# A change to a kernel

A Trainium2 kernel in raw Bass. Each change is traced through the code before it is run; then its result is given, and at the end why.

## The inputs

From the reference program:

~~~python
D_MODEL = 1024
BATCH = 1
SEQ = 512
DEPTH = 4
N_MIXERS = 3
N_HEADS = 16
HEAD_DIM = 64
Q_DIM = N_HEADS * HEAD_DIM
N_KV_HEADS = 4
GQA_GROUP = N_HEADS // N_KV_HEADS
WINDOW = 128
BLOCK = 128
GMLP_WIDTH = D_MODEL
GMLP_CHUNK = 128
GMLP_GROUPS = 8
GMLP_GROUP_DIM = GMLP_WIDTH // GMLP_GROUPS
KV_RANK = 128
IDX_HEADS = 8
IDX_DIM = 64
TOPK_MAX = 256
REL_BUCKETS = 32
REL_MAX_DIST = 128
D_FF = 2816
CONV_WIDTH = 3
EPS = 1e-6
SWA_IN = (N_HEADS + 2 * N_KV_HEADS) * HEAD_DIM
DSA_SPLITS = (Q_DIM, Q_DIM + KV_RANK, Q_DIM + KV_RANK + IDX_HEADS * IDX_DIM, Q_DIM + KV_RANK + IDX_HEADS * IDX_DIM + IDX_DIM)
DSA_IN = DSA_SPLITS[3] + IDX_HEADS
kernel_name = 'hybrid_swa_gmlp_dsa_convffn'
~~~

The reference program's inputs, by name, type and shape:

~~~text
x: float32 [1, 512, 1024]
rel_bias: float32 [32, 16]
l0_norm_pre_mix: float32 [1024]
l0_norm_post_mix: float32 [1024]
l0_attn_w_in: float32 [1024, 1536]
l0_attn_sinks: float32 [16]
l0_attn_w_out: float32 [1024, 1024]
l0_norm_pre_ffn: float32 [1024]
l0_norm_post_ffn: float32 [1024]
l0_ffn_w_up: float32 [1024, 5632]
l0_ffn_conv_w: float32 [3, 5632]
l0_ffn_conv_b: float32 [5632]
l0_ffn_w_down: float32 [2816, 1024]
l1_norm_pre_mix: float32 [1024]
l1_norm_post_mix: float32 [1024]
l1_gmlp_w_in: float32 [1024, 2048]
l1_gmlp_ln_g: float32 [1024]
l1_gmlp_ln_b: float32 [1024]
l1_gmlp_w_s: float32 [8, 128, 128]
l1_gmlp_b_s: float32 [8, 128]
l1_gmlp_w_out: float32 [1024, 1024]
l1_norm_pre_ffn: float32 [1024]
l1_norm_post_ffn: float32 [1024]
l1_ffn_w_up: float32 [1024, 5632]
l1_ffn_conv_w: float32 [3, 5632]
l1_ffn_conv_b: float32 [5632]
l1_ffn_w_down: float32 [2816, 1024]
l2_norm_pre_mix: float32 [1024]
l2_norm_post_mix: float32 [1024]
l2_dsa_w_in: float32 [1024, 1736]
l2_dsa_kv_norm: float32 [128]
l2_dsa_kidx_norm: float32 [64]
l2_dsa_w_uk: float32 [128, 16, 64]
l2_dsa_w_uv: float32 [128, 16, 64]
l2_dsa_w_out: float32 [1024, 1024]
l2_norm_pre_ffn: float32 [1024]
l2_norm_post_ffn: float32 [1024]
l2_ffn_w_up: float32 [1024, 5632]
l2_ffn_conv_w: float32 [3, 5632]
l2_ffn_conv_b: float32 [5632]
l2_ffn_w_down: float32 [2816, 1024]
l3_norm_pre_mix: float32 [1024]
l3_norm_post_mix: float32 [1024]
l3_attn_w_in: float32 [1024, 1536]
l3_attn_sinks: float32 [16]
l3_attn_w_out: float32 [1024, 1024]
l3_norm_pre_ffn: float32 [1024]
l3_norm_post_ffn: float32 [1024]
l3_ffn_w_up: float32 [1024, 5632]
l3_ffn_conv_w: float32 [3, 5632]
l3_ffn_conv_b: float32 [5632]
l3_ffn_w_down: float32 [2816, 1024]
~~~

## The kernel

This version passes the check below. Parts that the changes do not touch are left out, as marked.

~~~python
import math
from contextlib import ExitStack
import numpy as np
import concourse.bass as bass
from concourse import mybir
P = 128
D = 1024
SEQ = 512
DEPTH = 4
KT = D // P
TT = SEQ // P
HEADS = 16
HD = 64
KV_HEADS = 4
PAIRS = HEADS // 2
FF = 2816
FFT = FF // P
GROUPS = 8
IDX_HEADS = 8
TOPK = 128
BUCKETS = 32
MAX_DIST = 128
EPS = 1e-6
RING = 4
RAW = 2
AHEAD = RING
KINDS = [i % 3 for i in range(DEPTH)]
IN_SLABS = {0: 12, 1: 16, 2: 16}
OUT_SLABS = D // P
UP_SLABS = 2 * FFT
LAYER_SLABS = [IN_SLABS[k] + OUT_SLABS + UP_SLABS + FFT for k in KINDS]
BASE = [sum(LAYER_SLABS[:i]) for i in range(DEPTH)]
SLABS = sum(LAYER_SLABS)
UNITS = PAIRS * TT
ATT = {0: 0, 2: 1, 3: 2}
MASKED = -1.0e30
FUTURE = -1.0e38
TAKEN = -3.0e38
REV = 384
# ... lines 40 to 47 left out
def build(nc, slabs, x_in, gains, conv, sinks, rel_bias, onehot, wsT, ln_g, ln_b, b_s, kv_g, kidx_g, out):
    f32, f32r, bf16 = mybir.dt.float32, mybir.dt.float32r, mybir.dt.bfloat16
    ALU = mybir.AluOpType
    ACT = mybir.ActivationFunctionType
    AX = mybir.AxisListType
    bias_dram = nc.dram_tensor("bias_dram", [P, HEADS, 2 * P], f32, kind="Internal").ap()
    bias_rows = nc.dram_tensor("bias_rows", [HEADS, REV], f32, kind="Internal").ap()
    with ExitStack() as ctx:
        def sb(name, shape, dt=f32):
            return ctx.enter_context(nc.sbuf_tensor(name, shape, dt))
        def sem(name):
            return ctx.enter_context(nc.semaphore(name))
        raw = sb("raw", [P, RAW, D])
        w_hi = sb("w_hi", [P, RING, D], f32r)
        w_lo = sb("w_lo", [P, RING, D], f32r)
        x = sb("x", [P, TT, D])
        h_hi = sb("h_hi", [P, KT, SEQ], f32r)
        h_lo = sb("h_lo", [P, KT, SEQ], f32r)
        act = sb("act", [P, 24, SEQ])
        a_hi = sb("a_hi", [P, 2, SEQ], f32r)
        a_lo = sb("a_lo", [P, 2, SEQ], f32r)
        vbuf = sb("vbuf", [P, TT, D])
        work = sb("work", [P, 4, D])
# ... lines 71 to 77 left out
        ident = sb("ident", [P, P])
# ... lines 79 to 100 left out
        ps = ctx.enter_context(nc.psum_tensor("ps", [P, 8, SEQ], f32))
        raw_in = [sem(f"raw_in{r}") for r in range(RAW)]
        hi_made = sem("hi_made")
        lo_made = sem("lo_made")
        w_used = sem("w_used")
# ... lines 106 to 119 left out
        m_done = sem("m_done")
        post_ss = sem("post_ss")
# ... lines 122 to 126 left out
        pre_ss = sem("pre_ss")
# ... lines 128 to 130 left out
        xn_made = sem("xn_made")
        xn_T = sem("xn_T")
# ... lines 133 to 139 left out
        a_hi_made = sem("a_hi_made")
        a_made = sem("a_made")
# ... lines 142 to 191 left out
        K_AT, Q_AT, QI_AT, SC_AT, KI_AT = 8, 16, 0, 4, 7
        WS = act[:, 8:10, :].rearrange("p a (g t) -> p (a g) t", t=P)
        LNG = act[:, 10:12, :]
        LNB = act[:, 12:14, :]
        BS = act[:, 14:16, :].rearrange("p a (g t) -> p (a g) t", t=P)
        U_AT = 16
        EXTRA = 5
        def two(ap):
            return ap.rearrange("p (a b) -> p a b", a=2)
        def toks(t):
            return slice(t * P, (t + 1) * P)
        def lagged(i, j, lag):
            j -= lag
            if j < 0:
                if isinstance(i, int) and i == 0:
                    return None
                return i - 1, j + 2 * TT
            return i, j
        def unit_no(a, i, j):
            return 2 * TT * i + (UNITS * a + j)
        def keys(kind, b):
            return list(range(b + 1)) if kind == 2 else [t for t in (b - 1, b) if t >= 0]
        def score_banks(kind, par):
            if kind == 0:
                return two(ps[:, 2 * par, :])
            return ps[:, 2 * par:2 * par + 2, :]
        def unit_places(b):
            return [(work[:, row, off:off + 2 * keys_] if b != 1 else g_pre[:, more:more + 2 * keys_])
                    .rearrange("p (e c) -> p e c", e=2)
                    for row, more in (((0, 0), (2, SEQ)) if b == 3 else ((1, 0), (3, SEQ)))
                    for off, keys_ in [(6 * P if b == 0 else 0, (b + 1) * P)]]
        def out_bank(kind, par):
            return 2 * par + 1 if kind == 0 else 6
        def outT_bank(kind, j):
            return 6 + j // TT if kind == 0 else 7
        BODIES = PAIRS // 2
        O_LAG = {0: 2 + 2, 2: 4}
        T_LAG = {0: 2, 2: 3}
        block = ctx.enter_context(nc.Block())
        @block.sync
        def _(sp):
            for r in range(RAW):
                sp.dma_start(raw[:, r, :], slabs[r]).then_inc(raw_in[r], 16)
            with sp.Fori(1, SLABS // RAW) as i:
                for r in range(RAW):
                    sp.wait_ge(lo_made, RAW * i + (r - RAW + 1))
                    sp.dma_start(raw[:, r, :], slabs[RAW * i + r]).then_inc(raw_in[r], 16)
            sp.wait_ge(out_done, 16 * TT)
        @block.gpsimd
        def _(pool):
            pool.memset(ident[:, :], 0.0).then_inc(consts_made, 1)
            pool.memset(ident16[:, :], 0.0).then_inc(consts_made, 1)
            pool.wait_ge(consts_made, 2)
            for m in (ident, ident16):
                pool.affine_select(out=m[:, :], in_=m[:, :], compare_op=ALU.not_equal, fill=1.0, base=0,
                                   pattern=[[-1, P]], channel_multiplier=1).then_inc(consts_made, 1)
            def mask_bias(a, kind):
                pool.wait_ge(bias_in, 16 * (a + 1))
                cur = bias[:, :, P:2 * P]
                pool.affine_select(out=cur, in_=cur, compare_op=ALU.is_ge, fill=MASKED, base=0,
                                   pattern=[[0, HEADS], [-1, P]], channel_multiplier=1).then_inc(bias_ready, 1)
                prev = bias[:, :, 0:P]
                if kind == 0:
                    pool.wait_ge(bias_ready, BIAS_READY[a] - 1)
                    pool.affine_select(out=prev, in_=prev, compare_op=ALU.is_gt, fill=MASKED, base=0,
                                       pattern=[[0, HEADS], [1, P]], channel_multiplier=-1).then_inc(bias_ready, 1)
            def stage_queries(a):
                pool.wait_ge(halves_made, 1)
                pool.wait_ge(q_ev, PAIRS * (a + 1))
                def body(i, first):
                    for j in range(2 * TT):
                        b = j % TT
                        if not (first and j < TT):
                            pool.wait_ge(s_done, unit_no(a, i, j) - TT + 1)
                        pool.wait_ge(halves_made, 1)
                        pool.tensor_tensor(q_stage[:, b, :, :],
                                           act[:, 2 * i + (Q_AT + j // TT), toks(b)].unsqueeze(1).to_broadcast([P, 2, P]),
                                           halves[:, :, :], ALU.mult).then_inc(q_staged, 1)
                body(0, True)
                with pool.Fori(1, BODIES) as i:
                    body(i, False)
            for L, kind in enumerate(KINDS):
                if kind == 1:
                    pool.wait_ge(layer_in, 64)
                    pool.affine_select(out=WS, in_=WS, compare_op=ALU.is_ge, fill=0.0, base=0,
                                       pattern=[[0, GROUPS], [1, P]], channel_multiplier=-1).then_inc(ws_masked, 1)
                else:
                    mask_bias(ATT[L], kind)
                if kind == 2:
                    for b in range(1, TT):
                        pool.wait_ge(isc_sum, IDX_HEADS * b)
                        last = act[:, SC_AT + b - 1, toks(b)]
                        pool.affine_select(out=last, in_=last, compare_op=ALU.is_ge, fill=FUTURE, base=0,
                                           pattern=[[-1, P]], channel_multiplier=1).then_inc(isc_causal, 1)
                if kind != 1:
                    stage_queries(ATT[L])
        @block.scalar
        def _(sc):
            def split_hi(c, i=0):
                if isinstance(i, int) and c + 4 * i >= SLABS:
                    return
                sc.wait_ge(raw_in[c % RAW], 32 * i + 16 * (c // RAW + 1))
                if not (isinstance(i, int) and c + 4 * i < RING):
                    sc.wait_ge(w_used, 4 * i + (c - RING + 1))
                sc.activation(w_hi[:, c % RING, :], raw[:, c % RAW, :], ACT.Copy).then_inc(hi_made, 1)
            def load_gains(k, post=True, pre=True):
                if k > 0 and post:
                    sc.wait_ge(xn_made, TT * k)
                    sc.dma_start(g_post[:, :], gains[2 * k - 1].partition_broadcast(P)).then_inc(gains_in, 16)
                if k < 2 * DEPTH and pre:
                    sc.dma_start(g_pre[:, :], gains[2 * k].partition_broadcast(P)).then_inc(gains_in, 16)
# ... lines 303 to 313 left out
            def load_bias():
                sc.dma_start(bias[:, :, :], bias_dram).then_inc(bias_in, 16)
            def norms(k, n):
                post, pre = k > 0, k < 2 * DEPTH
                def sq_post(t):
                    if t < TT - 1:
                        sc.wait_ge(m_done, (TT - 1) * (k - 1) + t + 1)
                    else:
                        sc.wait_ge(w_used, n)
                    if t == 2 and pre:
                        sc.wait_ge(pre_ss, TT * k + 2)
                    elif t > 0:
                        sc.wait_ge(post_ss, TT * (k - 1) + t)
                    sc.activation(two(work[:, 1, :]), ps[:, 2 * t:2 * t + 2, :], ACT.Square,
                                  accum_out=ss[:, t:t + 1]).then_inc(post_ss, 1)
                def root_post(t):
                    sc.wait_ge(post_ms, TT * (k - 1) + t + 1)
                    sc.activation(rt[:, t:t + 1], ms[:, t:t + 1], ACT.Sqrt).then_inc(post_rt, 1)
                def sq_pre(t):
                    if post:
                        sc.wait_ge(x_new, TT * (k - 1) + t + 1)
                    else:
                        sc.wait_ge(x_loaded[t], 16)
                    if post and t in (0, 2):
                        sc.wait_ge(post_ss, TT * (k - 1) + t + 2)
                    elif t > 0:
                        sc.wait_ge(pre_ss, TT * k + t)
                    sc.activation(work[:, 1, :], x[:, t, :], ACT.Square,
                                  accum_out=ss[:, 4 + t:5 + t]).then_inc(pre_ss, 1)
                def root_pre(t):
                    sc.wait_ge(pre_ms, TT * k + t + 1)
                    sc.activation(rt[:, 4 + t:5 + t], ms[:, 4 + t:5 + t], ACT.Sqrt).then_inc(pre_rt, 1)
                def hi(t):
                    sc.wait_ge(xn_T, TT * k + t + 1)
                    sc.activation(h_hi[:, :, toks(t)], ps[:, 2 * t:2 * t + 2, :].rearrange(
                        "p a (k t) -> p (a k) t", t=P), ACT.Copy).then_inc(h_hi_made, 1)
                def store(t):
                    sc.wait_ge(x_new, TT * (k - 1) + t + 1)
                    sc.dma_start(out[0, toks(t), :], x[:, t, :]).then_inc(out_done, 16)
                for t in (0, 2):
                    if post:
                        sq_post(t)
                        sq_post(t + 1)
                    if pre and t == 2:
                        hi(0)
                        hi(1)
                    if post:
                        root_post(t)
                    if post and t == 0:
                        root_post(1)
                    if pre:
                        sq_pre(t)
                    if pre and t == 2:
                        split_hi(n + 2)
                    if pre:
                        root_pre(t)
                    if pre and t == 2:
                        split_hi(n + 3)
                    if post and t == 2:
                        root_post(3)
                        if pre:
                            hi(2)
                    if pre:
                        sq_pre(t + 1)
                        root_pre(t + 1)
                    if not pre:
                        store(t)
                        store(t + 1)
                if pre:
                    if not post:
                        hi(2)
                    hi(3)
            def down(n0, tiles, ready, r0, first=False):
                def a_part(c, i=0):
                    sc.wait_ge(ready, 4 * i + (r0 + c + 1))
                    if not (isinstance(i, int) and 4 * i + c < 2):
                        sc.wait_ge(w_used, 4 * i + (n0 + c - 1))
                    sc.wait_ge(consts_in, 16 * EXTRA)
                    sc.activation(a_hi[:, c % 2, :], act[:, 4 * i + c, :], ACT.Copy).then_inc(a_hi_made, 1)
                if first:
                    a_part(0)
                    a_part(1)
                    return
                loops = (tiles - 2) // 4 if n0 + tiles < SLABS else (tiles - AHEAD) // 4
                if loops < 2:
                    loops = 0
                if loops:
                    with sc.Fori(0, loops) as i:
                        for j in range(4):
                            a_part(j + 2, i)
                            split_hi(n0 + j + AHEAD, i)
                for c in range(4 * loops, tiles - 2):
                    a_part(c + 2)
                    split_hi(n0 + c + AHEAD)
            def attention(L):
                a, kind = ATT[L], KINDS[L]
                def evac_pT(i, j):
                    u, b = unit_no(a, i, j), j % TT
                    pT = unit_places(b)[1]
                    w = len(keys(kind, b)) * P
                    sc.wait_ge(pT_done, u + 1)
                    if not (isinstance(i, int) and i == 0 and j < TT):
                        sc.wait_ge(o_done, u - TT + 1)
                    sc.activation(pT[:, :, 0:w], ps[:, 4:6, 0:w], ACT.Copy).then_inc(pT_ev, 1)
                def exps(i, j):
                    u, b = unit_no(a, i, j), j % TT
                    scores = unit_places(b)[0]
                    w = len(keys(kind, b)) * P
                    sc.wait_ge(sm_ready, u + 1)
                    for e in range(2):
                        s = scores[:, e, 0:w]
                        last = sc.activation(s, s, ACT.Exp, bias=negm[:, b, e:e + 1],
                                             accum_out=den[:, b, e:e + 1])
                    if kind == 0:
                        last = sc.activation(es[:, b, :], es_in[:, b, :], ACT.Exp)
                    last.then_inc(p_made, 1)
                def evac_oT(i, j):
                    u = unit_no(a, i, j)
                    sc.wait_ge(oT_done, u + 1)
                    sc.wait_ge(consts_in, 16 * EXTRA)
                    sc.activation(act[:, 2 * i + j // TT, :], ps[:, outT_bank(kind, j), :], ACT.Copy).then_inc(oT_ev, 1)
                lag = T_LAG[kind]
                def step(i, j, fresh=True):
                    if (v := lagged(i, j, O_LAG[kind] + 2)) and v[1] % TT == TT - 1:
                        evac_oT(*v)
                    if (v := lagged(i, j, lag)) and (fresh or j < lag):
                        evac_pT(*v)
                    if fresh:
                        exps(i, j)
                for j in range(2 * TT):
                    step(0, j)
                with sc.Fori(1, BODIES) as i:
                    for j in range(2 * TT):
                        step(i, j)
                down(BASE[L] + IN_SLABS[kind], OUT_SLABS, oT_ev, PAIRS * a, first=True)
                for j in range(O_LAG[kind] + 2):
                    step(BODIES, j, fresh=False)
# ... lines 451 to 517 left out
            def ffn_up(L, n0):
                def pair(c, i=0):
                    par = c % 2
                    n = 4 * i + (n0 + 2 * c)
                    for e in range(2):
                        sc.wait_ge(w_used, n + e + 1)
                        if not e and not (isinstance(i, int) and i == 0):
                            sc.wait_ge(gated, 2 * i + (FFT * L + c - 1))
                        sc.wait_ge(consts_in, 16 * EXTRA)
                        t = 4 * i + (2 * c + e)
                        sc.activation(work[:, par, e * SEQ:(e + 1) * SEQ], ps[:, 2 * par + e, :], ACT.Identity,
                                      bias=conv_sb[:, L, t, 3:4], scale=conv_sb[:, L, t, 2:3]).then_inc(tap2, 1)
                    split_hi(n0 + 2 * c + AHEAD, i)
                    sc.wait_ge(tap0, 4 * i + (UP_SLABS * L + 2 * c + 1))
                    sc.activation(work[:, par, 0:SEQ], work[:, par, 0:SEQ], ACT.Silu).then_inc(silu_done, 1)
                    split_hi(n0 + 2 * c + 1 + AHEAD, i)
                for c in range(2):
                    pair(c)
                with sc.Fori(1, FFT // 2 - 1) as i:
                    for c in range(2):
                        pair(c, i)
                pair(0, FFT // 2 - 1)
                down(n0 + UP_SLABS, FFT, gated, FFT * L, first=True)
                pair(1, FFT // 2 - 1)
# ... lines 542 to 583 left out
        def _(ve):
            def split_lo(c, i=0):
                if isinstance(i, int) and c + 4 * i >= SLABS:
                    return
                ve.wait_ge(hi_made, 4 * i + (c + 1))
                ve.tensor_tensor(w_lo[:, c % RING, :], raw[:, c % RAW, :], w_hi[:, c % RING, :].bitcast(f32),
                                 ALU.subtract).then_inc(lo_made, 1)
            def norms(k, n):
                post, pre = k > 0, k < 2 * DEPTH
# ... lines 593 to 595 left out
                else:
                    ve.wait_ge(gains_in, 32 * k + (16 if pre else 0))
                def ms_post(t):
                    ve.wait_ge(post_ss, p0 + t + 1)
                    ve.tensor_scalar(ms[:, t:t + 1], ss[:, t:t + 1], 1.0 / D, EPS, ALU.mult, ALU.add).then_inc(post_ms, 1)
                def add(t):
                    ve.wait_ge(post_rt, p0 + t + 1)
                    ve.reciprocal(rinv[:, t:t + 1], rt[:, t:t + 1]).then_inc(post_r, 1)
                    ve.wait_ge(post_r, p0 + t + 1)
                    ve.scalar_tensor_tensor(two(work[:, 0, :]), ps[:, 2 * t:2 * t + 2, :], rinv[:, t:t + 1],
                                            two(g_post[:, :]), ALU.mult, ALU.mult).then_inc(post_y, 1)
                    ve.wait_ge(post_y, p0 + t + 1)
                    ve.tensor_tensor(x[:, t, :], x[:, t, :], work[:, 0, :], ALU.add).then_inc(x_new, 1)
                def ms_pre(t):
                    ve.wait_ge(pre_ss, q0 + t + 1)
                    ve.tensor_scalar(ms[:, 4 + t:5 + t], ss[:, 4 + t:5 + t], 1.0 / D, EPS,
                                     ALU.mult, ALU.add).then_inc(pre_ms, 1)
                def norm(t):
                    ve.wait_ge(pre_rt, q0 + t + 1)
                    ve.reciprocal(rinv[:, 4 + t:5 + t], rt[:, 4 + t:5 + t]).then_inc(pre_r, 1)
                    ve.wait_ge(pre_r, q0 + t + 1)
                    ve.scalar_tensor_tensor(work[:, 2 + t % 2, :], x[:, t, :], rinv[:, 4 + t:5 + t], g_pre[:, :],
                                            ALU.mult, ALU.mult).then_inc(xn_made, 1)
                def lo(t):
                    ve.wait_ge(h_hi_made, q0 + t + 1)
                    ve.tensor_tensor(h_lo[:, :, toks(t)], ps[:, 2 * t:2 * t + 2, :].rearrange(
                        "p a (k t) -> p (a k) t", t=P), h_hi[:, :, toks(t)].bitcast(f32), ALU.subtract).then_inc(h_made, 1)
                if post:
                    ms_post(0)
                    ms_post(1)
                    add(0)
                    add(1)
                if pre:
                    ms_pre(0)
                    norm(0)
                    ms_pre(1)
                    norm(1)
                if post:
                    ms_post(2)
                if pre:
                    lo(0)
                    lo(1)
                if post:
                    add(2)
                    ms_post(3)
                if not pre:
                    add(3)
                    return
                split_lo(n + 2)
                ms_pre(2)
                split_lo(n + 3)
                norm(2)
                if post:
                    add(3)
                    lo(2)
                ms_pre(3)
                norm(3)
                if not post:
                    lo(2)
                lo(3)
            def down(n0, tiles, a0, first=False):
                def a_part(c, i=0):
                    ve.wait_ge(a_hi_made, 4 * i + (a0 + c + 1))
                    ve.tensor_tensor(a_lo[:, c % 2, :], act[:, 4 * i + c, :], a_hi[:, c % 2, :].bitcast(f32),
                                     ALU.subtract).then_inc(a_made, 1)
                if first:
                    a_part(0)
                    a_part(1)
                    return
                loops = (tiles - 2) // 4 if n0 + tiles < SLABS else (tiles - AHEAD) // 4
                if loops < 2:
                    loops = 0
                if loops:
                    with ve.Fori(0, loops) as i:
                        for j in range(4):
                            a_part(j + 2, i)
                            split_lo(n0 + j + AHEAD, i)
                for c in range(4 * loops, tiles - 2):
                    a_part(c + 2)
                    split_lo(n0 + c + AHEAD)
            def attention(L):
                a, kind = ATT[L], KINDS[L]
                def add_bias(i, j):
                    u, b, par = unit_no(a, i, j), j % TT, j % 2
                    w = len(keys(kind, b)) * P
                    near = min(w, 2 * P)
                    tail = w - near
                    h = 4 * i + 2 * (j // TT)
                    s = unit_places(b)[0]
                    ve.wait_ge(s_done, u + 1)
                    if not (isinstance(i, int) and i == 0 and j < TT):
                        ve.wait_ge(pT_done, u - TT + 1)
                    ve.wait_ge(bias_ready, BIAS_READY[a])
                    last = ve.tensor_tensor(s[:, :, tail:w], score_banks(kind, par)[:, :, tail:w],
                                            bias[:, bass.ds(h, 2), 2 * P - near:2 * P], ALU.add)
                    if tail:
                        last = ve.tensor_tensor(s[:, :, 0:tail], score_banks(kind, par)[:, :, 0:tail],
                                                bias[:, bass.ds(h, 2), 0:1].to_broadcast([P, 2, tail]), ALU.add)
                    last.then_inc(s_added, 1)
                def maxima(i, j):
                    u, b = unit_no(a, i, j), j % TT
                    w = len(keys(kind, b)) * P
                    ve.wait_ge(s_added, u + 1)
                    ve.tensor_reduce(mx[:, b, :], unit_places(b)[0][:, :, 0:w], AX.X, ALU.max).then_inc(s_max, 1)
# ... lines 700 to 708 left out
                def sink_in(i, j):
                    b, h, w0 = j % TT, 4 * i + 2 * (j // TT), a // 2
                    ve.wait_ge(negm_made, unit_no(w0, i, j) + 1)
                    ve.tensor_tensor(es_in[:, b, :], negm[:, b, :], sink_sb[:, w0, bass.ds(h, 2)],
                                     ALU.add).then_inc(sm_ready, 1)
                def total(i, j):
                    u, b = unit_no(a, i, j), j % TT
                    ve.wait_ge(p_made, u + 1)
                    ve.tensor_tensor(dsum[:, b, :], den[:, b, :], es[:, b, :], ALU.add).then_inc(dsum_made, 1)
# ... lines 718 to 829 left out
            def dsa_in(L):
# ... lines 831 to 869 left out
                for k in range(rounds):
                    for b in range(1, TT):
                        if k:
                            ve.wait_ge(top_rep, (k - 1) * (TT - 1) + b)
                        ve.max(top8[:, b - 1, :], act[:, SC_AT + b - 1, 0:(b + 1) * P]).then_inc(top_max, 1)
                    for b in range(1, TT):
                        score = act[:, SC_AT + b - 1, 0:(b + 1) * P]
                        ve.wait_ge(top_max, k * (TT - 1) + b)
                        ve.match_replace(score, top8[:, b - 1, :], score, TAKEN).then_inc(top_rep, 1)
                    if k < 10:
                        split_lo(n + 6 + k + AHEAD)
                for b in range(1, TT):
                    ve.wait_ge(top_rep, (rounds - 1) * (TT - 1) + b)
                    ve.tensor_scalar(mask[:, b - 1, 0:(b + 1) * P], act[:, SC_AT + b - 1, 0:(b + 1) * P],
                                     0.5 * (FUTURE + TAKEN), MASKED, ALU.is_gt, ALU.mult).then_inc(mask_made, 1)
            def ffn_up(L, n0):
                def pair(c, i=0):
                    par = c % 2
                    u0 = 4 * i + (UP_SLABS * L + 2 * c)
                    for tap, done, before, sh in ((1, tap1, tap2, 1), (0, tap0, tap1, 2)):
                        for e in range(2):
                            y = work[:, par, e * SEQ + sh:(e + 1) * SEQ]
                            t = 4 * i + (2 * c + e)
                            ve.wait_ge(before, u0 + e + 1)
                            ve.scalar_tensor_tensor(y, ps[:, 2 * par + e, 0:SEQ - sh], conv_sb[:, L, t, tap:tap + 1], y,
                                                    ALU.mult, ALU.add).then_inc(done, 1)
                    split_lo(n0 + 2 * c + AHEAD, i)
                    ve.wait_ge(silu_done, 2 * i + (FFT * L + c + 1))
                    ve.wait_ge(tap0, u0 + 2)
                    ve.tensor_tensor(act[:, 2 * i + c, :], work[:, par, 0:SEQ], work[:, par, SEQ:D],
                                     ALU.mult).then_inc(gated, 1)
                    split_lo(n0 + 2 * c + 1 + AHEAD, i)
                for c in range(2):
                    pair(c)
                with ve.Fori(1, FFT // 2 - 1) as i:
                    for c in range(2):
                        pair(c, i)
                pair(0, FFT // 2 - 1)
                down(n0 + UP_SLABS, FFT, 30 * L + OUT_SLABS, first=True)
                pair(1, FFT // 2 - 1)
            ve.memset(halves[:, :, :], 0.0).then_inc(halves_zero, 1)
            ve.wait_ge(halves_zero, 1)
            ve.memset(halves[0:HD, 0, :], 1.0)
            ve.memset(halves[HD:P, 1, :], 1.0).then_inc(halves_made, 1)
            split_lo(0)
            split_lo(1)
            norms(0, 0)
            for L, kind in enumerate(KINDS):
                n1 = BASE[L] + IN_SLABS[kind]
# ... lines 919 to 930 left out
        def _(pe):
# ... lines 932 to 940 left out
            def forward_half(n, bank, half):
                s, two_tiles = n % RING, slice(half * 2 * P, (half + 1) * 2 * P)
                for k in range(KT):
                    hi, lo = w_hi[:, s, k * P:(k + 1) * P], w_lo[:, s, k * P:(k + 1) * P]
                    o = ps[:, bank, two_tiles]
                    pe.matmul(o, hi, h_hi[:, k, two_tiles], start=k == 0, stop=False)
                    pe.matmul(o, hi, h_lo[:, k, two_tiles], start=False, stop=False)
                    last = pe.matmul(o, lo, h_hi[:, k, two_tiles], start=False, stop=k == KT - 1)
                if half:
                    last.then_inc(w_used, 1)
            def forward_pair_tile(n, bank, t):
                s = n % RING
                o = ps[:, bank + t // 2, 256 * (t % 2):256 * (t % 2) + 256]
                for k in range(KT):
                    hi, lo = h_hi[:, k, toks(t)], h_lo[:, k, toks(t)]
                    whi, wlo = w_hi[:, s:s + 2, k * P:(k + 1) * P], w_lo[:, s:s + 2, k * P:(k + 1) * P]
                    pe.matmul(o, hi, whi, start=k == 0, stop=False)
                    pe.matmul(o, hi, wlo, start=False, stop=False)
                    last = pe.matmul(o, lo, whi, start=False, stop=k == KT - 1)
                if t == TT - 1:
                    last.then_inc(w_used, 2)
            def forward_pair(n, bank):
                pe.wait_ge(lo_made, n + 2)
                for t in range(TT):
                    forward_pair_tile(n, bank, t)
            def down(n0, tiles, a0, free):
                def block_of(c, i, t, first=False, final=False):
                    s = (n0 + c) % RING
                    hi, lo = a_hi[:, c % 2, toks(t)], a_lo[:, c % 2, toks(t)]
                    for a, w, begin, end in ((hi, w_hi, first, False), (hi, w_lo, False, False), (lo, w_hi, False, final)):
                        for half in range(2):
                            last = pe.matmul(ps[:, 2 * t + half, :], a, w[:, s, half * SEQ:(half + 1) * SEQ],
                                             start=begin, stop=end)
                    return last
                def arrived(c, i=0):
                    pe.wait_ge(a_made, 4 * i + (a0 + c + 1))
                    pe.wait_ge(lo_made, 4 * i + (n0 + c + 1))
                def tile(c, i=0):
                    arrived(c, i)
                    first = isinstance(i, int) and c + 4 * i == 0
                    for t in ([t for t in range(TT) if t not in free] + list(free) if first else range(TT)):
                        if first and t in free:
                            pe.wait_ge(*free[t])
                        last = block_of(c, i, t, first=first)
                    last.then_inc(w_used, 1)
                for c in range(4):
                    tile(c)
                loops = (tiles - 6) // 4
                if loops > 0:
                    with pe.Fori(1, 1 + loops) as i:
                        for c in range(4):
                            tile(c, i)
                for c in range(4 + 4 * max(loops, 0), tiles - 2):
                    tile(c)
                arrived(tiles - 2)
                arrived(tiles - 1)
                for t in range(TT):
                    last = block_of(tiles - 2, 0, t)
                    if t == TT - 1:
                        last.then_inc(w_used, 1)
                    last = block_of(tiles - 1, 0, t, final=True)
                    last.then_inc(m_done if t < TT - 1 else w_used, 1)
            def norms_and(k, n, kinds):
                def transposes(t):
                    pe.wait_ge(xn_made, TT * k + t + 1)
                    for q in range(KT):
                        last = pe.transpose(ps[:, 2 * t + q // 4, (q % 4) * P:(q % 4 + 1) * P],
                                            work[:, 2 + t % 2, q * P:(q + 1) * P], ident[:, :])
                    last.then_inc(xn_T, 1)
                def part(g, half):
                    if kinds[g]:
                        forward_pair_tile(n + 2 * g, 2 * g, 2 * half)
                    else:
                        forward_half(n + 2 * g, 2 * g, half)
                    if g == 1 and half == 0:
                        transposes(2)
                    if kinds[g]:
                        forward_pair_tile(n + 2 * g, 2 * g, 2 * half + 1)
                    else:
                        forward_half(n + 2 * g + 1, 2 * g + 1, half)
                transposes(0)
                transposes(1)
                pe.wait_ge(lo_made, n + 2)
                pe.wait_ge(h_made, TT * k + 2)
                part(0, 0)
                pe.wait_ge(lo_made, n + 4)
                part(1, 0)
                transposes(3)
                pe.wait_ge(h_made, TT * k + 4)
                part(0, 1)
                part(1, 1)
# ... lines 1032 to 1050 left out
                def transposes(i, j):
                    u, b = unit_no(a, i, j), j % TT
                    probs = unit_places(b)[0]
                    pe.wait_ge(p_made, u + 1)
                    if not (isinstance(i, int) and i == 0 and j < 1):
                        pe.wait_ge(pT_ev, u)
                    for e in range(2):
                        for t in range(len(keys(kind, b))):
                            last = pe.transpose(ps[:, 4 + e, toks(t)], probs[:, e, toks(t)], ident[:, :])
                    last.then_inc(pT_done, 1)
# ... lines 1061 to 1083 left out
                def step(i, j, fresh=True):
                    if fresh:
                        scores(i, j)
                    for stage, n in ((transposes, lag), (values, lag + 1), (out_T, O_LAG[kind] + 1)):
                        if (v := lagged(i, j, n)) and (fresh or j < n):
                            stage(*v)
# ... lines 1090 to 1177 left out
            def ffn_up(L, n0):
                def pair(c, i=0):
                    par = c % 2
                    pe.wait_ge(tap0, 4 * i + (UP_SLABS * L + 2 * c - 2))
                    forward(n0 + 2 * c, i, 2 * par)
                    forward(n0 + 2 * c + 1, i, 2 * par + 1)
                with pe.Fori(1, FFT // 2) as i:
                    for c in range(2):
                        pair(c, i)
# ... lines 1187 to 1189 left out
            for L, kind in enumerate(KINDS):
# ... lines 1191 to 1195 left out
                else:
                    attention(L)
                    free = {3: (oT_ev, PAIRS * (ATT[L] + 1))}
                down(n1, OUT_SLABS, 30 * L, free)
                norms_and(2 * L + 1, n2, (False, False))
                ffn_up(L, n2)
                free = {0: (tap0, UP_SLABS * (L + 1) - 2), 1: (tap0, UP_SLABS * (L + 1))}
                down(n2 + UP_SLABS, FFT, 30 * L + OUT_SLABS, free)
                if L + 1 < DEPTH:
                    norms_and(2 * L + 2, BASE[L + 1], in_kinds[KINDS[L + 1]])
BIAS_READY = [2, 3, 5]
def lay_out(inputs):
    def forward(w):
        n = w.shape[1] // P
        return list(w.reshape(KT, P, n, P).transpose(2, 1, 0, 3).reshape(n, P, D))
    def down(w):
        return list(w.reshape(-1, P, D))
    get = {k: np.asarray(v) for k, v in inputs.items()}
    slabs = []
    for L, kind in enumerate(KINDS):
# ... lines 1216 to 1234 left out
    for L in range(DEPTH):
        gains += [get[f"l{L}_{n}"] for n in ("norm_pre_mix", "norm_post_mix", "norm_pre_ffn", "norm_post_ffn")]
    conv = []
    for L in range(DEPTH):
# ... lines 1239 to 1247 left out
def kernel(**inputs):
# ... lines 1249 to 1252 left out
    args = [nc.dram_tensor(n, a.shape, mybir.dt.from_np(a.dtype), kind="ExternalInput").ap() for n, a in arrays.items()]
    out = nc.dram_tensor("out", (1, SEQ, D), mybir.dt.float32, kind="ExternalOutput").ap()
# ... lines 1255 to 1258 left out
~~~

## The check

Each version is built for the chip and then run in the instruction-level simulator with its race detector on. The run must end, and the outputs must be finite and agree with the reference within bounds. A version can fail by a data race, a semaphore race, a deadlock, NaN or inf, wrong values, a read of memory that it has not written, or a refusal by the build. The simulator fills memory that was never written with NaN and refuses most reads of bytes that still belong to an earlier tile. The race detector takes semaphore waits and drains, with what follows from them, as order. Queue order serves between TensorE's matmuls and transposes, except in the row-tile case below; on another engine it does not order a compute instruction's write after an earlier compute instruction's read, whatever the distance. It also counts as data races, when nothing orders them, two engines on one PSUM bank and 32-partition quadrant, reads included; two matmuls from different row tiles of one tiling mode into one bank and quadrant; and two Pool instructions in which different Q7 cores both read or both write the same 16 partitions, the cores being counted from each operand's start partition. A wait on an engine's compute instruction covers its earlier compute instructions. Most reads of SBUF or PSUM bytes last written under another tensor's name are refused, padding included.

## Change 1, to the kernel above

~~~diff
--- before.py
+++ after.py
@@ -196,6 +196,14 @@
         BS = act[:, 14:16, :].rearrange("p a (g t) -> p (a g) t", t=P)
         U_AT = 16
         EXTRA = 5
+        BOUNDARY = [0] + [n for b, k in zip(BASE, KINDS)
+                          for n in (b + IN_SLABS[k] + OUT_SLABS, b + IN_SLABS[k] + OUT_SLABS + UP_SLABS + FFT)]
+        SELECTING = [(BASE[L] + 10, BASE[L] + 20) for L in ATT if KINDS[L] == 2]
+        AFTER_POOL = [n + AHEAD for n in BOUNDARY] + [end for _, end in SELECTING]
+        def input_places(c, tiles):
+            if c >= tiles - 4:
+                return h_hi[:, c - tiles + 4, :], h_lo[:, c - tiles + 4, :]
+            return a_hi[:, c % 2, :], a_lo[:, c % 2, :]
         def two(ap):
             return ap.rearrange("p (a b) -> p a b", a=2)
         def toks(t):
@@ -270,6 +278,14 @@
                 body(0, True)
                 with pool.Fori(1, BODIES) as i:
                     body(i, False)
+            def split_lo(n, end):
+                if n > 0:
+                    pool.wait_ge(lo_made, n)
+                for c in range(n, end):
+                    pool.wait_ge(hi_made, c + 1)
+                    pool.tensor_tensor(w_lo[:, c % RING, :], raw[:, c % RAW, :], w_hi[:, c % RING, :].bitcast(f32),
+                                       ALU.subtract).then_inc(lo_made, 1)
+            split_lo(0, AHEAD)
             for L, kind in enumerate(KINDS):
                 if kind == 1:
                     pool.wait_ge(layer_in, 64)
@@ -283,8 +299,12 @@
                         last = act[:, SC_AT + b - 1, toks(b)]
                         pool.affine_select(out=last, in_=last, compare_op=ALU.is_ge, fill=FUTURE, base=0,
                                            pattern=[[-1, P]], channel_multiplier=1).then_inc(isc_causal, 1)
+                    split_lo(BASE[L] + 10, BASE[L] + 20)
                 if kind != 1:
                     stage_queries(ATT[L])
+                for n in BOUNDARY[2 * L + 1:2 * L + 3]:
+                    if n < SLABS:
+                        split_lo(n, n + AHEAD)
         @block.scalar
         def _(sc):
             def split_hi(c, i=0):
@@ -320,8 +340,8 @@
                         sc.wait_ge(m_done, (TT - 1) * (k - 1) + t + 1)
                     else:
                         sc.wait_ge(w_used, n)
-                    if t == 2 and pre:
-                        sc.wait_ge(pre_ss, TT * k + 2)
+                    if t > 0 and pre:
+                        sc.wait_ge(pre_ss, TT * k + t)
                     elif t > 0:
                         sc.wait_ge(post_ss, TT * (k - 1) + t)
                     sc.activation(two(work[:, 1, :]), ps[:, 2 * t:2 * t + 2, :], ACT.Square,
@@ -334,8 +354,8 @@
                         sc.wait_ge(x_new, TT * (k - 1) + t + 1)
                     else:
                         sc.wait_ge(x_loaded[t], 16)
-                    if post and t in (0, 2):
-                        sc.wait_ge(post_ss, TT * (k - 1) + t + 2)
+                    if post:
+                        sc.wait_ge(post_ss, TT * (k - 1) + t + 1)
                     elif t > 0:
                         sc.wait_ge(pre_ss, TT * k + t)
                     sc.activation(work[:, 1, :], x[:, t, :], ACT.Square,
@@ -350,61 +370,59 @@
                 def store(t):
                     sc.wait_ge(x_new, TT * (k - 1) + t + 1)
                     sc.dma_start(out[0, toks(t), :], x[:, t, :]).then_inc(out_done, 16)
-                for t in (0, 2):
-                    if post:
+                if not post:
+                    for t in range(TT):
+                        if t == 2:
+                            hi(0)
+                        sq_pre(t)
+                        root_pre(t)
+                        if t >= 2:
+                            split_hi(n + t)
+                            hi(t - 1)
+                    hi(3)
+                elif pre:
+                    for t in range(TT):
                         sq_post(t)
-                        sq_post(t + 1)
-                    if pre and t == 2:
-                        hi(0)
-                        hi(1)
-                    if post:
                         root_post(t)
-                    if post and t == 0:
-                        root_post(1)
-                    if pre:
+                        if t == 2:
+                            hi(0)
+                        if t >= 2:
+                            split_hi(n + 2 * t - 4)
                         sq_pre(t)
-                    if pre and t == 2:
-                        split_hi(n + 2)
-                    if pre:
                         root_pre(t)
-                    if pre and t == 2:
-                        split_hi(n + 3)
-                    if post and t == 2:
-                        root_post(3)
-                        if pre:
-                            hi(2)
-                    if pre:
-                        sq_pre(t + 1)
-                        root_pre(t + 1)
-                    if not pre:
-                        store(t)
-                        store(t + 1)
-                if pre:
-                    if not post:
-                        hi(2)
+                        if t >= 2:
+                            split_hi(n + 2 * t - 3)
+                            hi(t - 1)
                     hi(3)
+                else:
+                    for t in range(TT):
+                        sq_post(t)
+                        root_post(t)
+                        if t > 0:
+                            store(t - 1)
+                    store(3)
             def down(n0, tiles, ready, r0, first=False):
                 def a_part(c, i=0):
                     sc.wait_ge(ready, 4 * i + (r0 + c + 1))
-                    if not (isinstance(i, int) and 4 * i + c < 2):
+                    if c < tiles - 4 and not (isinstance(i, int) and 4 * i + c < 2):
                         sc.wait_ge(w_used, 4 * i + (n0 + c - 1))
                     sc.wait_ge(consts_in, 16 * EXTRA)
-                    sc.activation(a_hi[:, c % 2, :], act[:, 4 * i + c, :], ACT.Copy).then_inc(a_hi_made, 1)
+                    sc.activation(input_places(c, tiles)[0], act[:, 4 * i + c, :], ACT.Copy).then_inc(a_hi_made, 1)
                 if first:
                     a_part(0)
                     a_part(1)
                     return
-                loops = (tiles - 2) // 4 if n0 + tiles < SLABS else (tiles - AHEAD) // 4
-                if loops < 2:
-                    loops = 0
+                loops = (tiles - 5) // 4
                 if loops:
                     with sc.Fori(0, loops) as i:
                         for j in range(4):
                             a_part(j + 2, i)
                             split_hi(n0 + j + AHEAD, i)
-                for c in range(4 * loops, tiles - 2):
+                for c in range(4 * loops, tiles - 4):
                     a_part(c + 2)
                     split_hi(n0 + c + AHEAD)
+                a_part(tiles - 2)
+                a_part(tiles - 1)
             def attention(L):
                 a, kind = ATT[L], KINDS[L]
                 def evac_pT(i, j):
@@ -585,6 +603,8 @@
             def split_lo(c, i=0):
                 if isinstance(i, int) and c + 4 * i >= SLABS:
                     return
+                if c in AFTER_POOL and isinstance(i, int) and i == 0:
+                    ve.wait_ge(lo_made, c)
                 ve.wait_ge(hi_made, 4 * i + (c + 1))
                 ve.tensor_tensor(w_lo[:, c % RING, :], raw[:, c % RAW, :], w_hi[:, c % RING, :].bitcast(f32),
                                  ALU.subtract).then_inc(lo_made, 1)
@@ -620,59 +640,40 @@
                     ve.wait_ge(h_hi_made, q0 + t + 1)
                     ve.tensor_tensor(h_lo[:, :, toks(t)], ps[:, 2 * t:2 * t + 2, :].rearrange(
                         "p a (k t) -> p (a k) t", t=P), h_hi[:, :, toks(t)].bitcast(f32), ALU.subtract).then_inc(h_made, 1)
-                if post:
-                    ms_post(0)
-                    ms_post(1)
-                    add(0)
-                    add(1)
+                for t in range(TT):
+                    if post:
+                        ms_post(t)
+                        add(t)
+                    if pre:
+                        if t == 2:
+                            lo(0)
+                        ms_pre(t)
+                        norm(t)
+                        if t == 2:
+                            lo(1)
                 if pre:
-                    ms_pre(0)
-                    norm(0)
-                    ms_pre(1)
-                    norm(1)
-                if post:
-                    ms_post(2)
-                if pre:
-                    lo(0)
-                    lo(1)
-                if post:
-                    add(2)
-                    ms_post(3)
-                if not pre:
-                    add(3)
-                    return
-                split_lo(n + 2)
-                ms_pre(2)
-                split_lo(n + 3)
-                norm(2)
-                if post:
-                    add(3)
                     lo(2)
-                ms_pre(3)
-                norm(3)
-                if not post:
-                    lo(2)
-                lo(3)
+                    lo(3)
             def down(n0, tiles, a0, first=False):
                 def a_part(c, i=0):
+                    hi, lo = input_places(c, tiles)
                     ve.wait_ge(a_hi_made, 4 * i + (a0 + c + 1))
-                    ve.tensor_tensor(a_lo[:, c % 2, :], act[:, 4 * i + c, :], a_hi[:, c % 2, :].bitcast(f32),
-                                     ALU.subtract).then_inc(a_made, 1)
+                    ve.tensor_tensor(lo, act[:, 4 * i + c, :], hi.bitcast(f32), ALU.subtract).then_inc(a_made, 1)
                 if first:
                     a_part(0)
                     a_part(1)
                     return
-                loops = (tiles - 2) // 4 if n0 + tiles < SLABS else (tiles - AHEAD) // 4
-                if loops < 2:
-                    loops = 0
+                loops = (tiles - 5) // 4
                 if loops:
                     with ve.Fori(0, loops) as i:
                         for j in range(4):
                             a_part(j + 2, i)
                             split_lo(n0 + j + AHEAD, i)
-                for c in range(4 * loops, tiles - 2):
+                for c in range(4 * loops, tiles - 4):
                     a_part(c + 2)
                     split_lo(n0 + c + AHEAD)
+                a_part(tiles - 2)
+                a_part(tiles - 1)
             def attention(L):
                 a, kind = ATT[L], KINDS[L]
                 def add_bias(i, j):
@@ -876,8 +877,6 @@
                         score = act[:, SC_AT + b - 1, 0:(b + 1) * P]
                         ve.wait_ge(top_max, k * (TT - 1) + b)
                         ve.match_replace(score, top8[:, b - 1, :], score, TAKEN).then_inc(top_rep, 1)
-                    if k < 10:
-                        split_lo(n + 6 + k + AHEAD)
                 for b in range(1, TT):
                     ve.wait_ge(top_rep, (rounds - 1) * (TT - 1) + b)
                     ve.tensor_scalar(mask[:, b - 1, 0:(b + 1) * P], act[:, SC_AT + b - 1, 0:(b + 1) * P],
@@ -911,8 +910,6 @@
             ve.wait_ge(halves_zero, 1)
             ve.memset(halves[0:HD, 0, :], 1.0)
             ve.memset(halves[HD:P, 1, :], 1.0).then_inc(halves_made, 1)
-            split_lo(0)
-            split_lo(1)
             norms(0, 0)
             for L, kind in enumerate(KINDS):
                 n1 = BASE[L] + IN_SLABS[kind]
@@ -963,11 +960,18 @@
                 pe.wait_ge(lo_made, n + 2)
                 for t in range(TT):
                     forward_pair_tile(n, bank, t)
-            def down(n0, tiles, a0, free):
-                def block_of(c, i, t, first=False, final=False):
+            def transposes(k, t):
+                pe.wait_ge(xn_made, TT * k + t + 1)
+                for q in range(KT):
+                    last = pe.transpose(ps[:, 2 * t + q // 4, (q % 4) * P:(q % 4 + 1) * P],
+                                        work[:, 2 + t % 2, q * P:(q + 1) * P], ident[:, :])
+                last.then_inc(xn_T, 1)
+            def down(n0, tiles, a0, free, k):
+                def block_of(c, i, t, first=False):
                     s = (n0 + c) % RING
-                    hi, lo = a_hi[:, c % 2, toks(t)], a_lo[:, c % 2, toks(t)]
-                    for a, w, begin, end in ((hi, w_hi, first, False), (hi, w_lo, False, False), (lo, w_hi, False, final)):
+                    hi, lo = (part[:, toks(t)] for part in input_places(c, tiles))
+                    for a, w, begin, end in ((hi, w_hi, first, False), (hi, w_lo, False, False),
+                                             (lo, w_hi, False, c == tiles - 1)):
                         for half in range(2):
                             last = pe.matmul(ps[:, 2 * t + half, :], a, w[:, s, half * SEQ:(half + 1) * SEQ],
                                              start=begin, stop=end)
@@ -985,47 +989,48 @@
                     last.then_inc(w_used, 1)
                 for c in range(4):
                     tile(c)
-                loops = (tiles - 6) // 4
+                loops = (tiles - 8) // 4
                 if loops > 0:
                     with pe.Fori(1, 1 + loops) as i:
                         for c in range(4):
                             tile(c, i)
-                for c in range(4 + 4 * max(loops, 0), tiles - 2):
+                for c in range(4 + 4 * loops, tiles - 4):
                     tile(c)
-                arrived(tiles - 2)
-                arrived(tiles - 1)
                 for t in range(TT):
-                    last = block_of(tiles - 2, 0, t)
-                    if t == TT - 1:
-                        last.then_inc(w_used, 1)
-                    last = block_of(tiles - 1, 0, t, final=True)
-                    last.then_inc(m_done if t < TT - 1 else w_used, 1)
+                    for c in range(tiles - 4, tiles):
+                        if t == 0:
+                            arrived(c)
+                        last = block_of(c, 0, t)
+                        if t == TT - 1:
+                            last.then_inc(w_used, 1)
+                        if t == TT - 1 and c == tiles - 3 and k < 2 * DEPTH:
+                            transposes(k, 1)
+                    if t < TT - 1:
+                        last.then_inc(m_done, 1)
+                    if t == 2 and k < 2 * DEPTH:
+                        transposes(k, 0)
             def norms_and(k, n, kinds):
-                def transposes(t):
-                    pe.wait_ge(xn_made, TT * k + t + 1)
-                    for q in range(KT):
-                        last = pe.transpose(ps[:, 2 * t + q // 4, (q % 4) * P:(q % 4 + 1) * P],
-                                            work[:, 2 + t % 2, q * P:(q + 1) * P], ident[:, :])
-                    last.then_inc(xn_T, 1)
                 def part(g, half):
-                    if kinds[g]:
-                        forward_pair_tile(n + 2 * g, 2 * g, 2 * half)
-                    else:
-                        forward_half(n + 2 * g, 2 * g, half)
-                    if g == 1 and half == 0:
-                        transposes(2)
-                    if kinds[g]:
-                        forward_pair_tile(n + 2 * g, 2 * g, 2 * half + 1)
-                    else:
-                        forward_half(n + 2 * g + 1, 2 * g + 1, half)
-                transposes(0)
-                transposes(1)
-                pe.wait_ge(lo_made, n + 2)
+                    for e in range(2):
+                        if half == 0 and (e or kinds[g]):
+                            pe.wait_ge(lo_made, n + 2 * g + 2)
+                        elif half == 0:
+                            pe.wait_ge(lo_made, n + 2 * g + 1)
+                        if kinds[g]:
+                            forward_pair_tile(n + 2 * g, 2 * g, 2 * half + e)
+                        else:
+                            forward_half(n + 2 * g + e, 2 * g + e, half)
+                if k == 0:
+                    transposes(k, 0)
+                    transposes(k, 1)
+                else:
+                    transposes(k, 2)
                 pe.wait_ge(h_made, TT * k + 2)
                 part(0, 0)
-                pe.wait_ge(lo_made, n + 4)
+                if k == 0:
+                    transposes(k, 2)
+                transposes(k, 3)
                 part(1, 0)
-                transposes(3)
                 pe.wait_ge(h_made, TT * k + 4)
                 part(0, 1)
                 part(1, 1)
@@ -1196,11 +1201,11 @@
                 else:
                     attention(L)
                     free = {3: (oT_ev, PAIRS * (ATT[L] + 1))}
-                down(n1, OUT_SLABS, 30 * L, free)
+                down(n1, OUT_SLABS, 30 * L, free, 2 * L + 1)
                 norms_and(2 * L + 1, n2, (False, False))
                 ffn_up(L, n2)
                 free = {0: (tap0, UP_SLABS * (L + 1) - 2), 1: (tap0, UP_SLABS * (L + 1))}
-                down(n2 + UP_SLABS, FFT, 30 * L + OUT_SLABS, free)
+                down(n2 + UP_SLABS, FFT, 30 * L + OUT_SLABS, free, 2 * L + 2)
                 if L + 1 < DEPTH:
                     norms_and(2 * L + 2, BASE[L + 1], in_kinds[KINDS[L + 1]])
 BIAS_READY = [2, 3, 5]
~~~

### Trace

1. Hunks in order.
- Constants: `BOUNDARY`, `SELECTING`, `AFTER_POOL`, and `input_places`, which sends the last four tiles of a down product to `h_hi`/`h_lo`.
- Pool: a `split_lo(n, end)` writing `w_lo`, incrementing `lo_made`; called at the start, in kind 2 and at boundaries.
- Scalar `norms`: waits and order change; work row 1, `ss`, `h_hi`, PSUM pairs 2t.
- Scalar `down`: last four inputs go to `h_hi`; loop counts change.
- Vector `split_lo`: a `lo_made` wait for c in `AFTER_POOL`. Vector `norms`: reordered, its split_lo calls gone. Vector `down`: as scalar's.
- Vector `dsa_in`: ten splits removed. Start: two splits removed.
- PE: `transposes(k, t)` moves into `down`; the last four tiles run t-major; `norms_and` is reordered.

2. Slab numbers. Layer slabs: kind 0 is 12+8+44+22 = 86, kinds 1 and 2 are 90. KINDS = [0,1,2,0]; BASE = 0, 86, 176, 266; SLABS = 352. BOUNDARY = 0, 20, 86, 110, 176, 200, 266, 286, 352. SELECTING = (186, 196). AFTER_POOL = 4, 24, 90, 114, 180, 204, 270, 290, 356, 196. The value 356 exceeds SLABS, and vector's early return precedes its wait.

3. Does each slab get exactly one lo split? In `down(n0, tiles)` the vector loop splits n0+4 onward, c from 0 to tiles-5, so up to n0+tiles-1. Pool then does n..n+3 with n = n0+tiles. Previously c reached tiles-3, giving two more, and norms gave n+2 and n+3. Four moved to Pool, so the count closes. In the FFN, `ffn_up` splits n0+4 to n0+47, and down begins at n0+44+4; closed. For the last layer n0 = 330, tiles 22: splits 334..351, all. Pool's guard `if n < SLABS` skips 352. In dsa_in the removed `n + 6 + k + AHEAD` for k 0..9 with n = 176 is 186..195; Pool takes 186..195. This matches if n is BASE[L], which the removed line and the new range agree on.

4. Does the scalar side make the same hi splits? In `norms` with pre and post: t=2 gives `split_hi(n + 0)` and `split_hi(n + 1)`, t=3 gives n+2, n+3. In down up to n0+tiles-1. Closed. For k=0: `split_hi(n + 2)`, n+3 at t=2,3; slabs 0 and 1 are presumably split in the omitted start. `pair(1, FFT//2 - 1)` follows `down(first=True)` as before. Order of hi: monotone, as raw ring demands.

5. Loop counts. tiles=8: loops = 3//4 = 0; range(0,4): a_part 2..5, split 4..7; then 6, 7. With tiles=22: loops = 17//4 = 4; loop handles a_part 2..17, then range(16,18): a_part 18, 19, then 20, 21. In the loop c = j+2 is 2..5 with `c >= tiles-4 = 18` false, so a_hi by c%2. After: c=18, 19 use h slots 0, 1; 20, 21 slots 2, 3. For tiles=8: 2, 3 use a_hi; 4..7 use h 0..3. First parts 0, 1 use a_hi. PE: tiles 22 gives loops 3, Fori(1,4) covers 4..15, then range(16,18). Tiles 8: loops 0, range(4,4) empty. In PE's loop `tile(c, i)` c is 0..3, below 4 for tiles=8 (no loop) and below 18. Closed.

6. Is h_hi free when a_part writes it? The wait is dropped for c >= tiles-4. In the mixer down, readers of h_hi are the input projections; in FFN, the up projections. For the FFN, c=18: scalar waits `gated` for tile 18, which follows conv taps and the PE forward of that pair; later up pairs 19..21 still read all of h_hi! But a_part(18) on scalar comes after `pair(1, 10)`, the last pair c=21, whose `w_used` waits n+e+1 with n = n0+42 cover all up forwards of slab n0+43. Scalar has therefore waited w_used n0+44. Is that a wait before the write on the same engine? Yes. Vector's h_lo write follows a_hi_made. Closed for FFN. For a mixer, c=4: earlier a_part(2) waits w_used `n0 + 2 - 1 = n0+1`, with w_used counting every slab, so all input forwards through n0 are complete. This closes it for every kind, provided other h readers use w_used; gmlp and dsa are partly left out.

7. w_used value deadlock? Before, a_part(c) waited n0+c-1. a_part(2), (3) wait n0+1, n0+2: PE tiles 0, 1. Fine. For the FFN c=17 (i=3, j=3): waits n0+16, tile 15 done. Scalar split_hi(n0+j+4) waits w_used for slab n0+j to be released: n0+j+1. For c = tiles-5 (j = 3 for 8): wants tile 3 used, by PE `tile(3)`, needing a_made for 3; scalar a_part(5) before it waits `ready` and `consts_in`, not `w_used`. Good. So slabs 4..7 are split without waiting for PE's last-four block. a_part(6), (7) then follow.

8. The last four on PE: t=0 runs c=tiles-4..tiles-1 with `arrived`, needs a_made 4 more and lo_made n0+tiles. Supplied in steps 3 and 7. For t=0..2 `m_done` +1 each, three per k: sq_post waits `(TT-1)*(k-1)+t+1`, matching. At t=3 each c increments w_used, four in total; sq_post(3) waits w_used n = n0+tiles. Total consistent. `start` is set only for c=0, `stop` at tiles-1. Good.

9. Transposes in the down. `transposes(k, 0)` after t=2's blocks writes banks 0, 1 and waits xn_made 4k+1. That needs norm(0) on vector: ms_post(0), add(0), ms_pre(0), norm(0); scalar sq_post(0) (m_done first), root_post(0), sq_pre(0), root_pre(0). None requires t=2's m_done, because scalar's order is t=0 then t=1. Banks 0, 1 readers: sq_post(0) and add's y, before xn_made by chain. For transposes(k,1), after c = tiles-3 at t=3: xn_made 4k+2 needs sq_post(1) with m_done second, given at t=1. No cycle. PSUM banks 2, 3 read by t=1 post: complete. PE matmul then continues on banks 6, 7.

10. Scalar t=2: sq_post(2), root_post(2), hi(0), `split_hi(n+0)`, `split_hi(n+1)`. split_hi(n) waits w_used n-3, slab n-4 = c tiles-4, done at t=3's first. PE order at t=3: c=tiles-4, tiles-3 with increments, then transposes(k,1), then the others. hi(0) waits xn_T 4k+1: done. split_hi(n+1) waits n-2: after c=tiles-3, done before transposes(1). Order: split_hi(n), sq_pre(2), root_pre(2), split_hi(n+1), hi(1). hi(1) needs transposes(1). t=3: sq_post(3) needs w_used n. PE's tiles-2, tiles-1 follow transposes(1), whose need is vector norm(1). Fine.

11. Vector at t=2: ms_post(2), add(2), lo(0), ms_pre(2), norm(2), lo(1). norm(2) writes work row 2, read by transposes(0): lo(0) waited h_hi_made, which follows xn_T. So ordered, deadlock-free as scalar runs hi(0) before sq_pre(2). norm(3) writes row 3, read by transposes(1): lo(1) earlier waited h_hi_made q0+2. Closed. For k=0 scalar: hi(0), sq_pre(2), root_pre(2), split_hi(2), hi(1). Same.

12. Does hi(t) overwrite h_hi while down's last tiles still read it? hi(0) writes `h_hi[:, :, 0:128]`, all eight KT slots, tokens of t=0. The last four inputs sit in `h_hi[:, 0..3, :]`, and `toks(t)` picks tokens. PE at t=3 reads tokens 384..511 only. hi(0) writes tokens 0..127, read by t=0 blocks, finished before xn_T. hi(1) writes tokens 128..255, after t=1 blocks. hi(2) writes tokens 256..383, after xn_T 4k+3, from norms_and. hi(3) similarly. Disjoint from the readers, so closed. Vector's a_part reads h_hi as the whole row 0..511 with subtract; a_made precedes the PE's blocks, thus precedes xn_T. Closed too.

13. Row 1 of work and `ss`. sq_post(t), t>0 waits pre_ss 4k+t: sq_pre(t-1) wrote row 1. sq_pre(t) waits post_ss 4(k-1)+t+1. At sq_post(0) nothing new. ss columns differ. k=8 uses post_ss; closed. work row 0 in add is same-engine: post_y(t+1) write after reading in add(t); x_new wait for that read? add(t)'s last op increments x_new, and the next writer's waits include post_rt(t+1). In the new order scalar sq_pre(t) waits x_new t+1, root_pre follows, and vector norm(t) waits pre_rt, which carries x_new; closed. For k=8 there is no pre: root_post(t+1) does not wait x_new(t), since `store(t)` comes after root_post(t+1). Trace: sq_post(1) waits m_done and post_ss, root_post(1) waits post_ms(1). post_ms(1) comes from vector's ms_post(1), an instruction later than add(0) on vector.

14. Is that enough? add(1) writes work row 0 after `post_rt` p0+2, which follows post_ms p0+2, incremented by ms_post(1) issued after add(0)'s x_new op. The check says a wait on an engine's compute instruction covers its earlier compute instructions; add(1) also waits post_r. So row 0's earlier read is covered. The old code had add(0), add(1) back to back, relying on post_r of the reciprocal issued after the x_new op; same rule. Closed.

15. PSUM banks. Vector add reads banks 2t, 2t+1 while scalar reads another pair; sq_post(t) precedes by post_ss. Scalar hi(0) reads 0, 1, vector lo(0) waits h_hi_made. `part(0,0)` writes in banks 0, 1 after h_made 4k+2, i.e. lo(0), lo(1) read. part(0,0) does not touch 4..7. With k>0, transposes(2) to banks 4, 5 need add(2) (xn_made 3). It precedes the h_made wait: norm(2) precedes lo(1) on vector. Good. transposes(3) before part(1,0): part(1,0) writes in banks 2, 3, whose last reader is lo(1), waited. For kinds[0] true, forward_pair_tile(n,0,t) uses banks 0, 1; g=1 uses bank 2, 3. Fine.

16. norms_and lo_made waits: part(0,0) e=0 n+1, e=1 n+2; Pool makes n..n+3. Pool's wait `hi_made c+1`. Deadlock on Pool order? Boundary 2L+1 comes after stage_queries(L) and before the next layer's mask. For L=2: mask_bias, isc_causal, split 186..195, stage_queries. Pool for L+1's `mask_bias` follows boundary splits; its bias waits need nothing from Pool's later work. split_lo(186) waits lo_made 186, by vector in dsa_in (up to n+9) presumably before isc; split_hi on scalar for those exists. Vector's split 196 waits lo_made 196, after the selection. Boundary for L at Pool is after 2nd boundary; L=1's Pool affine on WS waits layer_in, earlier work: boundary 86 needs PE progress of layer 0's end and layer 1's norms only. Closed.

17. Who else orders the lo writes? Pool writes w_lo slot after `hi_made`, whose scalar op waited w_used, so PE's old reads are covered. raw: sp waits lo_made RAW*i+r-1. Semaphore race: lo_made is incremented by two engines. Pool waits lo_made n before its run, so vector's earlier increments are in. Vector waits lo_made c before resuming. Waiters between, such as PE `lo_made n+2`, can be met only by the ordered increments: Pool's own are in order on a queue. At c=4 vector waits 4; 24 falls in ffn_up pair(0) i=0, with literal int: c=24=n0+4, `n0 + 2*c + AHEAD` with c=0, i default 0. For 90, 180, 270 the splits lie in mixer input code, left out; 114, 204, 290 are ffn. c=90 must reach split_lo with i an int 0.

18. Pool to Pool: consecutive splits write different slots, read the same partitions by the same start, all at partition 0, so cores match. Pool operand dtype f32r output and bitcast f32 input in SBUF: vector does the same subtraction; SBUF only, legal. Pool rewriting slot c%4 at a distance of four: hi_made wait covers w_used, which covers PE's read after lo. For the 186..195 run, closed the same way.

19. PE work reads: ident on k=0 unchanged in substance. ffn scalar writes work rows 0, 1 (`par`) after norms: vector's add read of row 0 precedes xn_made. Rows 2, 3 used by transposes; unit_places in attention uses work rows 0, 1 only and g_pre; g_pre read by norm; gains loads with k > 0 and `post` wait xn_made. But the next pre gains into g_pre: load_gains calls left out, unchanged. For post, add(0..3) reads g_post, and vector's norms wait gains_in 32k+16 (32k for k=8), unchanged.

20. FFN down's free: `free` for t=0, 1 tile order at first unchanged. Scalar a_part for c=18 writes h slot 0, no earlier unread: the up projections' h was consumed (step 6). But vector's a_part reads h_hi then PE; later hi(0) slot covered. h_lo: lo(0) writes tokens 0..127 after hi; PE reads done. Closed. Down input tile c=16, 17 in a_hi: next down's a_part(0) writes a_hi without wait when c<2; prior PE reads completed at w_used, which sq_post(3) waited. Closed.

21. Weighing: every printed place closes. The riskiest new access is h_hi doubling as down input while hi(0) writes other tokens, closed by the `toks(t)` slices with xn_T. Second is lo_made shared by two engines, closed by Pool's `wait_ge(lo_made, n)` and `AFTER_POOL`. The left-out mixer input code remains a modest risk. The forecast is that the check passes.

Verdict before the run: it passes the check (chance of passing: 77 in 100).

### Result

The version passed the check.

## Why change 1 passed

A near version deadlocked:

~~~text
DeadlockException: Deadlock detected!
simulate(): machine quiescent with 22 timeline(s) still parked — deadlock:
  core 0 I-14122: parked on SemWait { wait: SyncWait { sync_type: semaphore, id: 103, ant_name: Some("lo_made"), wait_mode: sem_ge_reg, wait_value: None, wait_reg: Some("SP_tmp_61") }, receive_overhead_ns: 0 }
  core 0 I-3360: parked on SemWait { wait: SyncWait { sync_type: semaphore, id: 135, ant_name: Some("h_hi_made"), wait_mode: sem_ge_imm, wait_value: Some(1), wait_reg: None }, receive_overhead_ns: 7 }
[cut]
~~~

From that version to this one:

~~~diff
--- before.py
+++ after.py
@@ -373,10 +373,11 @@
                 if not post:
                     for t in range(TT):
+                        if t == 2:
+                            hi(0)
                         sq_pre(t)
                         root_pre(t)
                         if t >= 2:
                             split_hi(n + t)
-                            hi(t - 2)
-                    hi(2)
+                            hi(t - 1)
                     hi(3)
                 elif pre:
~~~

The easiest break is the first norm, k = 0, where scalar and vector feed each other. At t = 2 vector runs `lo(0)` before `ms_pre(2)`. `lo(0)` waits `h_hi_made` for 1, which only scalar's `hi(0)` supplies. Scalar's `root_pre(2)` waits `pre_ms` for 3, which only `ms_pre(2)` supplies. So `hi(0)` must stand ahead of `root_pre(2)`; the line `if t == 2:` with `hi(0)` before `sq_pre(t)` does that.

The near version issued `sq_pre(2)`, `root_pre(2)`, `split_hi(n + 2)` and only then `hi(t - 2)`, so each engine waited on the other. Its message has I-3360 parked on `h_hi_made` for 1, which fits vector's `lo(0)`. The park on `lo_made` is likely a consequence: scalar never reaches `split_hi(n + 2)`, so Pool's split stalls and the slab loads stop.

`hi(t - 1)` matters in the same way. Vector's `lo(1)` precedes `ms_pre(3)`, and `hi(1)` now precedes `root_pre(3)`. The earlier kernel was safe because scalar ran `hi(0)` and `hi(1)` before `sq_pre(2)`.

The rule comes from the code: each of these two instruction streams stops at an unmet wait, so the waits across them must not form a cycle.

On a chip. No chip run of this version is shown, and a pass in the simulator leaves that open.

The trace in hindsight. The forecast was right. Step 11 decided it: "deadlock-free as scalar runs hi(0) before sq_pre(2)", with the k = 0 order listed as `hi(0)`, `sq_pre(2)`, `root_pre(2)`, `split_hi(2)`, `hi(1)`. That is the order which the near version lacked. One step is partly false, without harm to the verdict: step 19 says that `unit_places` uses "work rows 0, 1 only and g_pre", but its printed pairs `((0, 0), (2, SEQ))` and `((1, 0), (3, SEQ))` also place the second buffer of each unit with `b != 1` in work row 2 or 3. Step 21 ranked the reuse of `h_hi` and the shared `lo_made` as riskier than this wait order.

Left-out code carried steps 3 and 4 (`n` in `dsa_in`; the start's splits of slabs 0 and 1), step 6 (the gmlp and dsa readers of `h_hi`), step 16 (vector's splits up to 186) and step 17 (slabs 90, 180, 270). For the checked run, the pass settles these doubts.

To carry over. When a change interleaves per-tile stages on two engines that signal each other, list both issue orders for every prologue variant, here the `not post` branch, and check that each producer stands before the first instruction on its engine that depends on the consumer's later work.
